# Scaled-residual rows (alpha times x1) for the accumulation buffer moved from the routing stage into the mixer's GpSimd tail, with the matching semaphore changes in both stages

A Trainium2 kernel in raw Bass, reviewed for correctness before it was run.

## The reference

~~~python
import jax, jax.numpy as jnp
from jax import lax
import numpy as np
D_MODEL = 1024
BATCH = 1
SEQ = 2048
DEPTH = 1
D_MIX = D_MODEL
D_MLSTM = D_MIX // 2
D_CONV = D_MIX - D_MLSTM
N_MLSTM_HEADS = 4
HEAD_DIM = D_MLSTM // N_MLSTM_HEADS
CONV_WIDTH = 3
CHUNK = 128
N_EXPERTS = 16
N_GROUPS = 4
EXPERTS_PER_GROUP = N_EXPERTS // N_GROUPS
TOP_K = 2
D_FF_EXPERT = D_MODEL // 2
EXPERT_BLOCK = 128
LN_EPS = 1e-5
ALPHA = (2 * DEPTH) ** 0.25
BETA = (8 * DEPTH) ** -0.25
OFF_Q = 0
OFF_K = OFF_Q + D_MLSTM
OFF_V = OFF_K + D_MLSTM
OFF_O = OFF_V + D_MLSTM
OFF_I = OFF_O + D_MLSTM
OFF_F = OFF_I + N_MLSTM_HEADS
OFF_B = OFF_F + N_MLSTM_HEADS
OFF_C = OFF_B + D_CONV
OFF_X = OFF_C + D_CONV
P_IN = OFF_X + D_CONV
kernel_name = "hybrid_mlstm_shortconv_grouped_moe_deepnorm"
def layer_norm(x, g, b):
    xf = x.astype(jnp.float32)
    mu = xf.mean(-1, keepdims=True)
    var = jnp.square(xf - mu).mean(-1, keepdims=True)
    return ((xf - mu) * lax.rsqrt(var + LN_EPS) * g.astype(jnp.float32) + b.astype(jnp.float32)).astype(x.dtype)
def mlstm_cell(q, k, v, i_pre, f_pre):
    b, s, h, dh = q.shape
    nc = s // CHUNK
    f32 = jnp.float32
    def chunks(t):
        return t.astype(f32).reshape(b, nc, CHUNK, h, -1).transpose(0, 3, 1, 2, 4)
    q = chunks(q)
    k = chunks(k) * (dh ** -0.5)
    v = chunks(v)
    ig = chunks(i_pre[..., None])[..., 0]
    logf = jax.nn.log_sigmoid(chunks(f_pre[..., None])[..., 0])
    a = jnp.cumsum(logf, axis=-1)
    g = a[..., -1]
    w_end = g[..., None] - a + ig
    m_loc = w_end.max(-1)
    e_end = jnp.exp(w_end - m_loc[..., None])
    c_loc = jnp.einsum('bhcsk,bhcsv->bhckv', k * e_end[..., None], v)
    n_loc = jnp.einsum('bhcs,bhcsk->bhck', e_end, k)
    def step(carry, xs):
        c_prev, n_prev, m_prev = carry
        c_l, n_l, m_l, g_c = xs
        m_new = jnp.maximum(g_c + m_prev, m_l)
        s_prev = jnp.exp(g_c + m_prev - m_new)
        s_loc = jnp.exp(m_l - m_new)
        c_new = s_prev[..., None, None] * c_prev + s_loc[..., None, None] * c_l
        n_new = s_prev[..., None] * n_prev + s_loc[..., None] * n_l
        return (c_new, n_new, m_new), (c_prev, n_prev, m_prev)
    init = (jnp.zeros((b, h, dh, dh), f32), jnp.zeros((b, h, dh), f32), jnp.zeros((b, h), f32))
    xs = (jnp.moveaxis(c_loc, 2, 0), jnp.moveaxis(n_loc, 2, 0), jnp.moveaxis(m_loc, 2, 0), jnp.moveaxis(g, 2, 0))
    _, (c_st, n_st, m_st) = lax.scan(step, init, xs)
    c_st = jnp.moveaxis(c_st, 0, 2)
    n_st = jnp.moveaxis(n_st, 0, 2)
    m_st = jnp.moveaxis(m_st, 0, 2)
    causal = jnp.tril(jnp.ones((CHUNK, CHUNK), dtype=bool))
    log_d = jnp.where(causal, a[..., :, None] - a[..., None, :] + ig[..., None, :], -jnp.inf)
    log_inter = a + m_st[..., None]
    m_out = jnp.maximum(log_inter, log_d.max(-1))
    dmat = jnp.exp(log_d - m_out[..., None])
    s_qk = jnp.einsum('bhcjd,bhcsd->bhcjs', q, k) * dmat
    e_inter = jnp.exp(log_inter - m_out)
    num = jnp.einsum('bhcjs,bhcsv->bhcjv', s_qk, v) + e_inter[..., None] * jnp.einsum('bhcjk,bhckv->bhcjv', q, c_st)
    den = s_qk.sum(-1) + e_inter * jnp.einsum('bhcjk,bhck->bhcj', q, n_st)
    h_t = num / jnp.maximum(jnp.abs(den), jnp.exp(-m_out))[..., None]
    return h_t.transpose(0, 2, 3, 1, 4).reshape(b, s, h, dh)
def hybrid_mixer(x, w_in, b_in, conv_w, mh_g, w_out):
    b, s, _ = x.shape
    p = x @ w_in + b_in
    q = p[..., OFF_Q:OFF_K].reshape(b, s, N_MLSTM_HEADS, HEAD_DIM)
    k = p[..., OFF_K:OFF_V].reshape(b, s, N_MLSTM_HEADS, HEAD_DIM)
    v = p[..., OFF_V:OFF_O].reshape(b, s, N_MLSTM_HEADS, HEAD_DIM)
    o = p[..., OFF_O:OFF_I]
    i_pre = p[..., OFF_I:OFF_F]
    f_pre = p[..., OFF_F:OFF_B]
    h = mlstm_cell(q, k, v, i_pre, f_pre)
    mu = h.mean(-1, keepdims=True)
    var = jnp.square(h - mu).mean(-1, keepdims=True)
    h = (h - mu) * lax.rsqrt(var + LN_EPS) * mh_g.astype(jnp.float32).reshape(N_MLSTM_HEADS, HEAD_DIM)
    y_m = (jax.nn.sigmoid(o.astype(jnp.float32)) * h.reshape(b, s, D_MLSTM)).astype(x.dtype)
    gate_b = p[..., OFF_B:OFF_C]
    gate_c = p[..., OFF_C:OFF_X]
    xc = p[..., OFF_X:P_IN]
    u = gate_c * xc
    conv = lax.conv_general_dilated(u, conv_w[:, None, :].astype(u.dtype), window_strides=(1,),
                                    padding=[(CONV_WIDTH - 1, 0)], dimension_numbers=('NWC', 'WIO', 'NWC'),
                                    feature_group_count=D_CONV)
    y_c = gate_b * conv
    return jnp.concatenate([y_m, y_c], axis=-1) @ w_out
def grouped_moe(x, router_w, router_b, w_gate, w_up, w_down):
    b, s, d = x.shape
    n = b * s
    xf = x.reshape(n, d)
    probs = jax.nn.softmax((xf @ router_w).astype(jnp.float32) + router_b.astype(jnp.float32), axis=-1)
    pg = probs.reshape(n, N_GROUPS, EXPERTS_PER_GROUP)
    grp = jnp.argmax(lax.top_k(pg, TOP_K)[0].sum(-1), axis=-1)
    in_grp = jnp.take_along_axis(pg, grp[:, None, None], axis=1)[:, 0]
    top_p, top_local = lax.top_k(in_grp, TOP_K)
    expert_idx = grp[:, None] * EXPERTS_PER_GROUP + top_local
    gates = top_p / top_p.sum(-1, keepdims=True)
    flat_e = expert_idx.reshape(-1)
    order = jnp.argsort(flat_e)
    e_sorted = flat_e[order]
    tok_sorted = order // TOP_K
    gate_sorted = gates.reshape(-1)[order]
    counts = jnp.bincount(flat_e, length=N_EXPERTS)
    padded = (counts + EXPERT_BLOCK - 1) // EXPERT_BLOCK * EXPERT_BLOCK
    pad_end = jnp.cumsum(padded)
    pad_start = pad_end - padded
    start = jnp.cumsum(counts) - counts
    dest = pad_start[e_sorted] + (jnp.arange(n * TOP_K) - start[e_sorted])
    n_blocks = (n * TOP_K + EXPERT_BLOCK - 1) // EXPERT_BLOCK + N_EXPERTS
    buf = jnp.zeros((n_blocks * EXPERT_BLOCK, d), x.dtype).at[dest].set(xf[tok_sorted])
    block_expert = jnp.minimum(
        jnp.searchsorted(pad_end, jnp.arange(n_blocks) * EXPERT_BLOCK, side='right'), N_EXPERTS - 1)
    def expert_block(args):
        xb, e = args
        hdn = jax.nn.silu(xb @ w_gate[e]) * (xb @ w_up[e])
        return hdn @ w_down[e]
    y_buf = lax.map(expert_block, (buf.reshape(n_blocks, EXPERT_BLOCK, d), block_expert)).reshape(-1, d)
    y = y_buf[dest] * gate_sorted[:, None].astype(x.dtype)
    return jnp.zeros_like(xf).at[tok_sorted].add(y).reshape(b, s, d)
def setup_inputs(seed: int = 0) -> dict:
    key = jax.random.key(seed)
    ks = jax.random.split(key, 16)
    f32 = jnp.float32
    x = jax.random.normal(ks[0], (BATCH, SEQ, D_MODEL), f32)
    col_scale = jnp.ones((P_IN,), f32).at[OFF_V:OFF_O].set(BETA).at[OFF_X:P_IN].set(BETA)
    w_in = jax.random.normal(ks[1], (DEPTH, D_MODEL, P_IN), f32) * (D_MODEL ** -0.5) * col_scale
    b_in = (0.02 * jax.random.normal(ks[2], (DEPTH, P_IN), f32)).at[:, OFF_F:OFF_B].add(
        jnp.linspace(3.0, 6.0, N_MLSTM_HEADS, dtype=f32))
    conv_w = jax.random.normal(ks[3], (DEPTH, CONV_WIDTH, D_CONV), f32) * (CONV_WIDTH ** -0.5)
    mh_norm_g = 1.0 + 0.02 * jax.random.normal(ks[4], (DEPTH, D_MLSTM), f32)
    w_out = jax.random.normal(ks[5], (DEPTH, D_MIX, D_MODEL), f32) * (D_MIX ** -0.5) * BETA
    ln_mix_g = 1.0 + 0.02 * jax.random.normal(ks[6], (DEPTH, D_MODEL), f32)
    ln_mix_b = 0.02 * jax.random.normal(ks[7], (DEPTH, D_MODEL), f32)
    router_w = jax.random.normal(ks[8], (D_MODEL, N_EXPERTS), f32) * (D_MODEL ** -0.5)
    router_b = 0.01 * jax.random.normal(ks[9], (N_EXPERTS,), f32)
    w_gate = jax.random.normal(ks[10], (DEPTH, N_EXPERTS, D_MODEL, D_FF_EXPERT), f32) * (D_MODEL ** -0.5)
    w_up = jax.random.normal(ks[11], (DEPTH, N_EXPERTS, D_MODEL, D_FF_EXPERT), f32) * (D_MODEL ** -0.5)
    w_down = jax.random.normal(ks[12], (DEPTH, N_EXPERTS, D_FF_EXPERT, D_MODEL), f32) * (D_FF_EXPERT ** -0.5) * BETA
    ln_moe_g = 1.0 + 0.02 * jax.random.normal(ks[13], (DEPTH, D_MODEL), f32)
    ln_moe_b = 0.02 * jax.random.normal(ks[14], (DEPTH, D_MODEL), f32)
    return {"x": x, "w_in": w_in, "b_in": b_in, "conv_w": conv_w, "mh_norm_g": mh_norm_g, "w_out": w_out,
            "ln_mix_g": ln_mix_g, "ln_mix_b": ln_mix_b, "router_w": router_w, "router_b": router_b,
            "w_gate": w_gate, "w_up": w_up, "w_down": w_down, "ln_moe_g": ln_moe_g, "ln_moe_b": ln_moe_b}
def reference(x, w_in, b_in, conv_w, mh_norm_g, w_out, ln_mix_g, ln_mix_b, router_w, router_b,
              w_gate, w_up, w_down, ln_moe_g, ln_moe_b):
    for l in range(DEPTH):
        mix = hybrid_mixer(x, w_in[l], b_in[l], conv_w[l], mh_norm_g[l], w_out[l])
        x = layer_norm(ALPHA * x + mix, ln_mix_g[l], ln_mix_b[l])
        ffn = grouped_moe(x, router_w, router_b, w_gate[l], w_up[l], w_down[l])
        x = layer_norm(ALPHA * x + ffn, ln_moe_g[l], ln_moe_b[l])
    return x
_drawn_inputs = setup_inputs
def setup_inputs(seed=0):
    import zlib
    import numpy as np
    out = dict(_drawn_inputs(seed))
    spreads = {}
    factors = {'mh_norm_g': 3.752, 'ln_moe_g': 2.744, 'ln_moe_b': 2.873}
    for name, (base, spread) in spreads.items():
        noise = np.random.default_rng([zlib.crc32(name.encode()), seed]).standard_normal(out[name].shape)
        drawn = base * np.exp(spread * noise) if base else spread * noise
        out[name] = __import__('jax').numpy.asarray(drawn.astype(out[name].dtype))
    for name, factor in factors.items():
        out[name] = (out[name] * factor).astype(out[name].dtype)
    return out
~~~

## The kernel before

This version passed the check below.

Parts that the change does not touch are left out, as marked.

~~~python
import concourse.bass as bass
from concourse import mybir
from contextlib import ExitStack
P = 128
F32 = mybir.dt.float32
F32R = mybir.dt.float32r
BF16 = mybir.dt.bfloat16
I32 = mybir.dt.int32
ALU = mybir.AluOpType
ACT = mybir.ActivationFunctionType
AX_ = mybir.AxisListType
LN_EPS = 1e-5
BANK = 512
MASKED = -1e30
LOWEST = -3e38
EXP_AND_LN = 6
def tensors(nc, ctx, stage):
    def sb(name, shape, dt=F32):
        return ctx.enter_context(nc.sbuf_tensor(f"{stage}_{name}", shape, dt))
    def ps(name, shape, dt=F32):
        return ctx.enter_context(nc.psum_tensor(f"{stage}_{name}", shape, dt))
    def sem(name):
        return ctx.enter_context(nc.semaphore(f"{stage}_{name}"))
    return sb, ps, sem
def wait_apart(engine, carrier, sem, value):
    engine.wait_ge(sem, value)
    engine.sem_inc(carrier, 1)
class Order:
    def __init__(self, engine, sem, per_turn, before=0):
        self.engine, self.sem, self.per_turn, self.before, self.n = engine, sem, per_turn, before, 0
    def step(self, instruction):
        self.n += 1
        instruction.then_inc(self.sem, 1)
    def due(self, turn=0):
        return self.sem, turn * self.per_turn + self.before + self.n
    def wait(self, turn=0):
        self.engine.wait_ge(*self.due(turn))
def mixer(nc, keep, x, w_in, b_in, conv_w, mh_g, w_out, ln_g, ln_b, x1_dram, alpha):
    S, D = x.shape
    DM = w_out.shape[0] // 2
    NH = 4
    DH = DM // NH
    TAPS = conv_w.shape[0]
    GT = BANK
    NG = S // GT
    NT = GT // P
    KC = D // P
    KH = KC // 2
    OFF_I = 4 * DM
    OFF_F = OFF_I + NH
    OFF_B = OFF_F + NH
    OFF_C = OFF_B + DM
    OFF_X = OFF_C + DM
    QB, KB, VB, OB, CB, XB, BB, OUT0, OUT1 = range(9)
    BLOCK_COL = {QB: 0, KB: DM, VB: 2 * DM, OB: 3 * DM, CB: OFF_C, XB: OFF_X, BB: OFF_B, OUT0: 0, OUT1: BANK}
    BY_CHANNEL = (QB, KB, CB, XB, BB)
    BY_ACT = (QB, CB)
    NB = 9
    ST = 2 * NB
    FULL = NB * NT
    N_ACT = len(BY_ACT) * NT
    N_DVE = FULL - N_ACT
    assert DH == P and D == 2 * BANK and DM == BANK and NT == NH and TAPS == 3
    W = DH + 1
    SLOT = {}
# ... lines 66 to 69 left out
    LAST_Y = 14
# ... lines 71 to 73 left out
    SIGMOID_STAGE = (8, 9, 11, 12)
    Y_CONV = 2 * BB + 1
# ... lines 76 to 82 left out
    with ctx:
        sb, ps, sem = tensors(nc, ctx, "mix")
        xTh, xTl = (sb(n, [P, KC, GT], F32R) for n in ("xT_high", "xT_low"))
        yTh, yTl = (sb(n, [P, KC, GT], F32R) for n in ("yT_high", "yT_low"))
        raw = sb("w_raw", [P, 2, KH, BANK])
        wh, wl = (sb(n, [P, 2, KH, BANK], F32R) for n in ("w_high", "w_low"))
        wgr = sb("w_gates_raw", [P, KC, 2 * NH])
        GC = 32 + NH
        wgh, wgl = (sb(n, [P, (KC - 1) * GC + P], F32R) for n in ("w_gates_high", "w_gates_low"))
        gates_h, gates_l = (w[:, 0:KC * GC].rearrange("p (c n) -> p c n", c=KC) for w in (wgh, wgl))
        qT = sb("qT", [P, NH, GT])
        kT = sb("kT", [P, NH, GT])
        V = sb("values", [P, NT, NH, W])
        OG = sb("o_gate", [P, NT, DM])
        CUR = keep.conv_or_residual
        CT = CUR[:, 0:NT * GT].rearrange("p (t n) -> p t n", t=NT)
        U = CUR[:, NT * GT:].rearrange("p (t n) -> p t n", t=NT)
        R = CUR[:, 0:NT * D].rearrange("p (t n) -> p t n", t=NT)
        lnb = keep.ln_bias
        halo = sb("u_halo", [P, NT, 2])
        XN = sb("x_rows", [P, 2, D])
        IG, FF, BR, CM = (sb(n, [NH, GT]) for n in ("row_i", "row_f", "row_b", "row_max"))
        MS = sb("row_m", [NH, NT + 1])
        GM = sb("row_g", [NH, NT])
        SPR = sb("row_decay", [NH, NT])
        ROWS = sb("rows", [P, GT])
        NAT = sb("columns", [P, NT, 4, NH])
        SPB = sb("decay", [P, NH, NT])
        DT = sb("decayed_scores", [P, NH, P])
        KE = sb("k_weighted", [P, NH, DH])
        YC = [a[:].rearrange("p h n -> p (h n)") for a in (DT, KE)]
        NU = sb("numerator", [P, NH, W])
        CS = sb("state", [P, NH, W])
# ... lines 116 to 144 left out
        stage_used = sem("stage_used")
        x_in = [sem(f"x_rows_in{k}") for k in range(2)]
        xt_ps = sem("xT_in_psum")
        xt_h = sem("xT_high_ready")
# ... lines 149 to 169 left out
        cl_ps = sem("chunk_state_in_psum")
        state_done = sem("state_updated")
        y_ps = sem("yT_in_psum")
        yh_done = sem("yT_high_ready")
        yl_done = sem("yT_low_ready")
        ych_done = sem("y_conv_high_ready")
        conv_done = sem("conv_group_done")
        first_x = [sem(f"first_rows_in{t}") for t in range(NT)]
        res_in = [sem(f"residual_in{t}") for t in range(NT)]
        lvar_done = sem("ln_var_ready")
        ln_gained = sem("ln_gain_applied")
        ln_done = sem("ln_normalised")
        x1_out = sem("x1_stored")
        dve_own = sem("dve_own")
        act_own = sem("act_own")
        pool_own = sem("pool_own")
        pool_idle = sem("pool_wait_carrier")
        dve_idle = sem("dve_wait_carrier")
        N_CONSTS = (6 + TAPS + 2 + 4) * 16
        def w_view(stage):
            b, half = stage // 2, stage % 2
            src = w_out if b >= OUT0 else w_in
            col = BLOCK_COL[b]
            return src[half * KH * P:(half + 1) * KH * P, col:col + BANK].rearrange("(c p) n -> p c n", p=P)
        def column(v):
# ... lines 195 to 197 left out
        def _(sp):
# ... lines 199 to 203 left out
            for t in range(NT):
                sp.dma_start(R[:, t], x[t * P:(t + 1) * P]).then_inc(first_x[t], 16)
            sp.dma_start(wgr[:], w_in[:, OFF_I:OFF_B].rearrange("(c p) n -> p c n", p=P)).then_inc(gates_w_in, 16)
            load_stage(0, 0, 0)
            for dst, off in ((bq, 0), (bk, DM), (bc_, OFF_C), (bx, OFF_X), (bb, OFF_B)):
                sp.dma_start(dst[:], column(b_in[off:off + DM]), allow_slow_non_contiguous=True).then_inc(consts_in, 16)
            sp.dma_start(mhg[:], column(mh_g), allow_slow_non_contiguous=True).then_inc(consts_in, 16)
            for k in range(TAPS):
                sp.dma_start(cw[:, k, :], column(conv_w[k]), allow_slow_non_contiguous=True).then_inc(consts_in, 16)
            sp.dma_start(bi[:], b_in[OFF_I:OFF_F].rearrange("(h a) -> h a", a=1)).then_inc(consts_in, 16)
            sp.dma_start(bf[:], b_in[OFF_F:OFF_B].rearrange("(h a) -> h a", a=1)).then_inc(consts_in, 16)
            for dst, v in ((bv, b_in[2 * DM:3 * DM]), (bo, b_in[3 * DM:4 * DM]), (lng, ln_g), (lnb, ln_b)):
                sp.dma_start(dst[:], v.partition_broadcast(P)).then_inc(consts_in, 16)
            with sp.Fori(0, NG) as g:
                for stage in range(1, ST):
                    load_stage(g, stage, 0)
                load_stage(g, 0, 1)
        POOL_TURN = NT
        @block.gpsimd
        def _(pool):
            own = Order(pool, pool_own, POOL_TURN)
            pool.memset(ident[:], 0.0).then_inc(consts_made, 1)
            pool.memset(mask[:], 0.0).then_inc(consts_made, 1)
            pool.memset(sel[:], 0.0).then_inc(consts_made, 1)
            pool.memset(identb[:], 0.0).then_inc(consts_made, 1)
            pool.wait_ge(consts_made, 4)
            for t in (ident, identb):
                pool.affine_select(out=t[:], in_=t[:], compare_op=ALU.not_equal, fill=1.0, base=0,
                                   pattern=[[-1, P]], channel_multiplier=1).then_inc(consts_made, 1)
            pool.affine_select(out=mask[:], in_=mask[:], compare_op=ALU.is_ge, fill=MASKED, base=0,
# ... lines 234 to 237 left out
            def loads(g):
                def load_next(t):
                    row = (g + 1) % NG * GT + t * P
                    pool.dma_start(XN[:, t % 2], x[bass.ds(row, P)]).then_inc(x_in[t % 2], 16)
                wait_apart(pool, pool_idle, xt_ps, g * NT + NT)
                for t in range(2):
                    load_next(t)
                wait_apart(pool, pool_idle, conv_done, (g + 1) * NT)
                for t in range(NT):
                    pool.dma_start(R[:, t], x[bass.ds(g * GT + t * P, P)]).then_inc(res_in[t], 16)
                for t in range(2, NT):
                    wait_apart(pool, pool_idle, xt_ps, g * NT + NT + t - 1)
                    load_next(t)
            with pool.Fori(0, NG - 1) as g:
                loads(g)
                for t in range(NT):
                    pool.wait_ge(ln_done, g * NT + t + 1)
                    own.step(pool.tensor_tensor(R[:, t], R[:, t], lnb[:], ALU.add))
                    wait_apart(pool, pool_idle, *own.due(g))
                    row = g * GT + t * P
                    pool.dma_start(x1_dram[bass.ds(row, P)], R[:, t]).then_inc(x1_out, 16)
            assert own.n == POOL_TURN
            loads(NG - 1)
            pool.wait_ge(x1_out, (NG - 1) * NT * 16)
            for k in range(2):
                pool.wait_ge(x_in[k], NG * NT // 2 * 16)
        ACT_TURN = 1 + NT + 2 + 2 * NT
        @block.scalar
        def _(act):
            own = Order(act, act_own, ACT_TURN)
            def split_stage(g, stage, after):
                n = g * ST + stage + after * ST
                use = g * NB + stage // 2 + after * NB
                act.wait_ge(raw_in[stage % 2], (use + 1) * 16)
                if stage % 2:
                    act.wait_ge(acc_full, g * FULL + stage // 2 * NT + after * FULL)
                else:
                    act.wait_ge(stage_used, use)
                act.activation(wh[:, stage % 2], raw[:, stage % 2], ACT.Copy).then_inc(split_h, 1)
            def take(g, stage, tiles):
                b = stage // 2
                if b not in BY_ACT or stage % 2 == 0:
                    if b == BB and stage % 2:
                        for t in tiles:
                            act.wait_ge(dve_out, g * N_DVE + dve_count(BB) * NT + t + 1)
                            act.activation(yTh[:, NH + t], YC[t % 2], ACT.Copy).then_inc(ych_done, 1)
                    return
                for t in tiles:
                    act.wait_ge(acc_full, g * FULL + b * NT + t + 1)
                    if b == QB:
                        act.activation(qT[:, t], acc[t][:], ACT.Identity, bias=bq[:, t:t + 1]).then_inc(act_out, 1)
                    else:
                        if t == 0:
                            act.wait_ge(x1_out, g * NT * 16)
                        act.activation(CT[:, t], acc[t][:], ACT.Identity, bias=bc_[:, t:t + 1]).then_inc(act_out, 1)
            def xt_tile(g, t, after):
                act.wait_ge(xt_ps, g * NT + t + 1 + after * NT)
                for k in range(2):
                    ins = act.activation(xTh[:, 4 * k:4 * k + 4, t * P:(t + 1) * P],
                                         aux[2 * (t % 2) + k][:].rearrange("p (c n) -> p c n", c=4), ACT.Copy)
                ins.then_inc(xt_h, 1)
            def sigmoid_o(g, t):
                act.wait_ge(dve_out, g * N_DVE + dve_count(OB) * NT + t + 1)
                own.step(act.activation(OG[:, t], OG[:, t], ACT.Exp, scale=-1.0))
                own.wait(g)
                own.step(act.activation(OG[:, t], OG[:, t], ACT.Ln, bias=1.0))
                own.wait(g)
                act.activation(OG[:, t], OG[:, t], ACT.Exp, scale=-1.0).then_inc(o_gate, 1)
            def extra(g, what, c):
                if what == "S1":
# ... lines 308 to 312 left out
                if what == "Y" or (what == "S1" and c > 0):
# ... lines 314 to 316 left out
                    for h in range(NH):
                        ins = act.activation(yTh[:, h, cy * P:(cy + 1) * P], a[:, h * P:(h + 1) * P],
                                             ACT.Copy, scale=mhg[:, h:h + 1])
                    ins.then_inc(yh_done, 1)
                if what == "S2":
                    act.wait_ge(num_ps, g * NT + c + 1)
                    act.wait_ge(y_ps, g * NT + c)
                    for h in range(NH):
                        o = (h % 2) * W
                        ins = act.activation(NU[:, h], aux[2 + h // 2][:, o:o + W], ACT.Copy,
                                             scale=NAT[:, c, 0, h:h + 1])
                    ins.then_inc(inter_done, 1)
                    act.wait_ge(var_done, g * NT + c + 1)
                    own.step(act.activation(rstd[:], mv[:, :, 1], ACT.Ln, bias=eps[:, 0:1]))
                    own.wait(g)
                    act.activation(rstd[:], rstd[:], ACT.Exp, scale=-0.5).then_inc(rs_done, 1)
                if what == "X":
                    xt_tile(g, c, 1)
# ... lines 335 to 340 left out
            act.wait_ge(gates_w_split, 2)
            act.activation(gates_h[:, :, 0:NH], wgr[:, :, 0:NH], ACT.Copy)
            act.activation(gates_h[:, :, 32:], wgr[:, :, NH:], ACT.Copy).then_inc(gates_w_split, 1)
            split_stage(0, 0, 0)
            act.wait_ge(dve_consts, 1)
            act.wait_ge(consts_in, N_CONSTS)
            with act.Fori(0, NG) as g:
                for stage in range(ST):
                    if stage == LAST_Y:
# ... lines 350 to 379 left out
                for t in range(NT):
                    act.wait_ge(ln_gained, g * NT + t + 1)
                    act.activation(R[:, t], R[:, t], ACT.Copy, scale=lrs[:, t:t + 1]).then_inc(ln_done, 1)
            assert own.n == ACT_TURN, own.n
        DVE_TURN = 58
        DVE_BEFORE = 0
        @block.vector
        def _(dve):
# ... lines 388 to 455 left out
            def extra(g, what, c):
# ... lines 457 to 473 left out
                if what == "S2":
# ... lines 475 to 492 left out
                    own.step(ins)
                    wait_apart(dve, dve_idle, *own.due(g))
                    for h in range(NH):
                        ins = dve.bn_aggr(mv[:, h], stat[:, h])
# ... lines 497 to 532 left out
            with dve.Fori(0, NG) as g:
                for stage in range(ST):
# ... lines 535 to 603 left out
                    take(g, stage, range(early.stop, NT))
                wait_apart(dve, dve_idle, *own.due(g))
                for t in range(NT):
                    ins = dve.bn_aggr(lmv[:, t], lstat[:, t])
# ... lines 608 to 614 left out
        def _(pe):
# ... lines 616 to 641 left out
            def xt_tile(g, t, after):
                n = g * NT + t + after * NT
                if after:
                    rows = XN[:, t % 2]
                    pe.wait_ge(x_in[t % 2], (g * (NT // 2) + t // 2 + 1) * 16)
                    if t == 0:
                        pe.wait_ge(yl_done, g * NT + NT)
# ... lines 649 to 732 left out
def route(nc, keep, x1_dram, acc_dram, router_w, router_b, w_gate, w_up, w_down, n_groups, alpha):
    S, D = x1_dram.shape
    NE = router_w.shape[1]
    PG = NE // n_groups
    NT = S // P
    KC = D // P
    NBW = keep.gather.shape[1]
    TOP = 2
    PAIR = 2 * P
    NP = S // PAIR
    MB = KC * PAIR // BANK
    ctx = ExitStack()
    with ctx:
        sb, ps, sem = tensors(nc, ctx, "route")
        X = sb("x1_rows", [P, 4, D])
        AX = sb("alpha_x1", [P, 4, D])
        XTh, XTl = (sb(n, [P, 2, KC, PAIR], F32R) for n in ("x1T_high", "x1T_low"))
        RW = sb("router_w", [P, KC, NE])
        RWh, RWl = (sb(n, [P, KC, P], F32R) for n in ("router_w_high", "router_w_low"))
        RB = sb("router_b", [NE, 1])
        LT = sb("logitsT", [NE, S])
        LG = sb("logits", [P, NT * NE])
        rows = sb("per_token", [P, 10, NT])
        HI, LO = (sb(n, [P, NT * n_groups, 2]) for n in ("pair_high", "pair_low"))
# ... lines 757 to 763 left out
        LOH = sb("slot_one_hot", [P, TOP * NT, P])
        RH = sb("block_one_hot", [P, TOP * NT, 2, NBW])
        BE = sb("block_over", [1, NBW, NE])
# ... lines 767 to 776 left out
        tokp1 = sb("token_plus_1", [P, NT])
        dump = sb("dump_row", [P, 1])
        ii = sb("iota_int", [P, P], I32)
        zero = sb("zero_rows", [P, D])
        pt = [ps(f"xT{k}", [P, BANK]) for k in range(MB)]
        plg = ps("logits_psum", [P, BANK])
        pcs = [ps(f"counts{k}", [P, BANK]) for k in range(2)]
        psl = ps("slots_psum", [P, BANK])
        x_in = [sem(f"x1_in{k}") for k in range(4)]
        w_in = sem("router_in")
        rw_zero, rw_high, rw_low = sem("router_w_padded"), sem("router_w_high_ready"), sem("router_w_low_ready")
        ax_done = sem("alpha_x1_ready")
        ax_out = [sem(f"alpha_x1_stored{k}") for k in range(4)]
        late_done, late_out = sem("late_tile_done"), sem("late_x1_stored")
        made = sem("iotas_made")
        t_ps = sem("x1T_in_psum")
        t_hi = sem("x1T_high_ready")
        t_lo = sem("x1T_low_ready")
        l_ps = sem("logitsT_in_psum")
        l_done = sem("logitsT_taken")
        lg_ps = sem("logits_in_psum")
        centred = sem("logits_centred")
        expd = sem("exp_ready")
        m_done = sem("choices_ready")
        c_ps = sem("counts_in_psum")
        oh_done = sem("one_hots_ready")
        s_ps = sem("slots_in_psum")
        zero_out = sem("dump_rows_zeroed")
        own_sem = sem("dve_own")
        pool_sem = sem("pool_own")
        sp_idle = sem("sp_wait_carrier")
        block = ctx.enter_context(nc.Block())
        @block.sync
        def _(sp):
            for t in range(2):
                sp.dma_start(X[:, t], x1_dram[t * P:(t + 1) * P]).then_inc(x_in[t], 16)
            sp.dma_start(RW[:], router_w.rearrange("(c p) n -> p c n", p=P)).then_inc(w_in, 16)
            sp.dma_start(RB[:], router_b.rearrange("(e a) -> e a", a=1)).then_inc(w_in, 16)
            for t in range(2, 4):
                sp.dma_start(X[:, t], x1_dram[t * P:(t + 1) * P]).then_inc(x_in[t], 16)
            with sp.Fori(1, NT // 4 - 1) as q:
                for t in range(4):
                    wait_apart(sp, sp_idle, t_ps, q * (2 * MB) + (t // 2 - 1) * MB)
                    sp.wait_ge(ax_done, q * 4 + t - 3)
                    sp.dma_start(X[:, t], x1_dram[bass.ds(q * 4 * P + t * P, P)]).then_inc(x_in[t], 16)
            sp.wait_ge(late_out, 4 * 16)
            for t in range(4):
                sp.wait_ge(t_ps, (NT // 2 - 2 + t // 2 - 1) * MB)
                sp.wait_ge(ax_done, NT - 7 + t)
                sp.dma_start(X[:, t], x1_dram[S - (4 - t) * P:S - (3 - t) * P]).then_inc(x_in[t], 16)
            for part in range(3):
                load_part(sp, keep, part, w_gate[0:1], w_up[0:1], w_down[0:1], keep.first_in)
            sp.wait_ge(made, 1)
            sp.dma_start(acc_dram[S:S + P], zero[:]).then_inc(zero_out, 16)
            sp.wait_ge(zero_out, 16)
        @block.gpsimd
        def _(pool):
            for t in (RWh, RWl):
                pool.memset(t[:].bitcast(F32), 0.0).then_inc(rw_zero, 1)
            late = keep.conv_or_residual[:, 0:4 * D].rearrange("p (t n) -> p t n", t=4)
            for t in range(4):
                pool.tensor_tensor(late[:, t], late[:, t], keep.ln_bias[:], ALU.add).then_inc(late_done, 1)
                pool.wait_ge(late_done, t + 1)
                row = S - (4 - t) * P
                pool.dma_start(x1_dram[row:row + P], late[:, t]).then_inc(late_out, 16)
            pool.memset(zero[:], 0.0).then_inc(made, 1)
            own = Order(pool, pool_sem, 0)
# ... lines 844 to 860 left out
            own.step(pool.affine_select(out=tri[:], in_=ones[:], compare_op=ALU.is_gt, fill=0.0, base=0,
                                        pattern=[[1, P]], channel_multiplier=-1))
            own.wait()
            pool.sem_inc(made, 1)
        @block.scalar
        def _(act):
            act.wait_ge(w_in, 32)
            act.wait_ge(rw_zero, 2)
            act.activation(RWh[:, :, 0:NE], RW[:], ACT.Copy).then_inc(rw_high, 1)
            with act.Fori(0, NP // 2) as q:
                for k in range(2):
                    p = 2 * q + k
                    for t in range(2):
                        act.wait_ge(x_in[2 * k + t], (q + 1) * 16)
                        act.wait_ge(ax_out[2 * k + t], q * 16)
                        act.activation(AX[:, 2 * k + t], X[:, 2 * k + t], ACT.Copy, scale=alpha).then_inc(ax_done, 1)
                        act.wait_ge(ax_done, p * 2 + t + 1)
                        act.dma_start(acc_dram[bass.ds(p * PAIR + t * P, P)], AX[:, 2 * k + t]).then_inc(ax_out[2 * k + t], 16)
                    act.wait_ge(l_ps, p - 1 if k else q * 2)
                    for m in range(MB):
                        act.wait_ge(t_ps, p * MB + m + 1)
                        act.activation(XTh[:, k, 2 * m:2 * m + 2], pt[m][:].rearrange("p (c n) -> p c n", c=2),
                                       ACT.Copy).then_inc(t_hi, 1)
            act.wait_ge(centred, 1)
            act.activation(LG[:], LG[:], ACT.Exp).then_inc(expd, 1)
            for t in range(4):
                act.wait_ge(ax_out[t], NP // 2 * 16)
        @block.tensor
        def _(pe):
            def transposes(p, k, use, first):
                for t in range(2):
                    pe.wait_ge(x_in[2 * k + t], (use + 1) * 16)
                for m in range(MB):
                    if not first:
                        pe.wait_ge(t_lo, (p - 1) * MB + m + 1)
                    for c in (2 * m, 2 * m + 1):
                        for t in range(2):
                            o = (c % 2) * PAIR + t * P
                            ins = pe.transpose(pt[m][:, o:o + P], X[:, 2 * k + t, c * P:(c + 1) * P], keep.ident[:])
                    ins.then_inc(t_ps, 1)
            def logits(p, k, first):
                if not first:
                    pe.wait_ge(l_done, p)
                out = plg[:, 0:PAIR]
                for c in range(KC):
                    if c % 2 == 0:
                        pe.wait_ge(t_lo, p * MB + c // 2 + 1)
                    pe.matmul(out, RWh[:, c], XTh[:, k, c], start=(c == 0), stop=False)
                    pe.matmul(out, RWh[:, c], XTl[:, k, c], start=False, stop=False)
# ... lines 910 to 914 left out
            logits(0, 0, True)
            with pe.Fori(0, NP // 2 - 1) as q:
                transposes(2 * q + 2, 0, q + 1, False)
                logits(2 * q + 1, 1, False)
                transposes(2 * q + 3, 1, q + 1, False)
                logits(2 * q + 2, 0, False)
            logits(NP - 1, 1, False)
            pe.wait_ge(l_done, NP)
            for t in range(NT):
                ins = pe.transpose(pt[0][:, t * NE:(t + 1) * NE], LT[:, t * P:(t + 1) * P], keep.ident[0:NE, 0:NE])
# ... lines 925 to 936 left out
        def _(dve):
            own = Order(dve, own_sem, 0)
            def do(instruction):
                own.step(instruction)
                own.wait()
            dve.wait_ge(w_in, 32)
            dve.wait_ge(rw_high, 1)
            dve.tensor_tensor(RWl[:, :, 0:NE], RW[:], RWh[:, :, 0:NE].bitcast(F32), ALU.subtract).then_inc(rw_low, 1)
            def low(p, k):
                for m in range(MB):
                    dve.wait_ge(t_hi, p * MB + m + 1)
                    sl = (slice(None), k, slice(2 * m, 2 * m + 2))
                    dve.tensor_tensor(XTl[sl], pt[m][:].rearrange("p (c n) -> p c n", c=2), XTh[sl].bitcast(F32),
                                      ALU.subtract).then_inc(t_lo, 1)
            def take(p):
                dve.wait_ge(l_ps, p + 1)
                cols = bass.ds(p * PAIR, PAIR)
                dve.tensor_scalar(LT[:, cols], plg[0:NE, 0:PAIR], RB[:, 0:1], None, ALU.add)\
                   .then_inc(l_done, 1)
            low(0, 0)
# ... lines 957 to 1072 left out
def load_part(engine, keep, part, w_gate, w_up, w_down, sem):
    D, F = w_gate.shape[1], w_gate.shape[2]
# ... lines 1075 to 1083 left out
def experts(nc, keep, x1_dram, acc_dram, w_gate, w_up, w_down):
    D = x1_dram.shape[1]
    NE, _, F = w_gate.shape
    KC = D // P
    FC = F // P
    NBLK = keep.gather.shape[1] - 2
    NGU, NDN = KC // 2, FC // 2
    NPAIR = NGU + NDN
    assert F == BANK and D == 2 * BANK and NBLK % 2 == 1
    ctx = ExitStack()
    with ctx:
# ... lines 1095 to 1097 left out
        X = sb("x_rows", [P, 2, D])
# ... lines 1099 to 1102 left out
        Y = sb("y_rows", [P, 2, D])
# ... lines 1104 to 1118 left out
        other_in, first_ready, last_index = sem("other_first_in"), sem("first_weights_in"), sem("last_index_ready")
        dve_own, pool_own, pool_idle = sem("dve_own"), sem("pool_own"), sem("pool_wait_carrier")
        def entry(engine, row, b):
            return engine.value_load(keep.table[0:1, row, bass.ds(b, 1)], min_val=0, max_val=(NE - 1, 1, NE, NE, 1, NBLK // 2)[row])
        def last_block(engine):
# ... lines 1124 to 1147 left out
        def _(pool):
            POOL_TURN = 4
            own = Order(pool, pool_own, POOL_TURN, 3)
            def gather(b, k):
                pool.indirect_dma_start(out=X[:, k], out_offset=None, in_=x1_dram,
                                        in_offset=bass.IndirectOffsetOnAxis(ap=gi[:, k:k + 1], axis=0))\
                    .then_inc(x_in[k], 16)
            def scatter(k):
                pool.indirect_dma_start(out=acc_dram, out_offset=bass.IndirectOffsetOnAxis(ap=si[:, k:k + 1], axis=0),
                                        in_=Y[:, k], in_offset=None, compute_op=ALU.add).then_inc(added, 16)
            for k in range(2):
                pool.tensor_copy(gi[:, k:k + 1], keep.gather[:, k:k + 1]).then_inc(pool_own, 1)
# ... lines 1160 to 1166 left out
            with pool.Fori(0, NBLK // 2) as j:
                on = entry(pool, 4, 2 * j + 1)
                with pool.If(on):
                    for i in range(2):
# ... lines 1171 to 1173 left out
                        own.step(pool.tensor_copy(gi[:, k:k + 1], keep.gather[:, bass.ds(b + 2, 1)]))
                        wait_apart(pool, pool_idle, *own.due(j))
                        gather(b + 2, k)
                        wait_apart(pool, y_free, added, (b - 1) * 16)
                        own.step(pool.tensor_copy(si[:, 1 - k:2 - k], keep.scatter[:, bass.ds(b - 1, 1)]))
                        pool.wait_ge(y_act, b)
                        pool.wait_ge(y_dve, b)
                        wait_apart(pool, pool_idle, *own.due(j))
                        scatter(1 - k)
            half = entry(pool, 5, 0)
            last = 2 * half
            wait_apart(pool, y_free, added, last * 16)
            pool.tensor_copy(si[:, 0:1], keep.scatter[:, bass.ds(last, 1)]).then_inc(last_index, 1)
            pool.wait_ge(last_index, 1)
            wait_apart(pool, pool_idle, y_act, last + 1)
            wait_apart(pool, pool_idle, y_dve, last + 1)
            scatter(0)
            wait_apart(pool, pool_idle, added, (last + 1) * 16)
            wait_apart(pool, pool_idle, x_in[0], (half + 2) * 16)
            wait_apart(pool, pool_idle, x_in[1], (half + 1) * 16)
            assert own.n == POOL_TURN
        @block.scalar
        def _(act):
# ... lines 1197 to 1202 left out
            def split(b, n, pairs, free):
                for u in pairs:
# ... lines 1205 to 1209 left out
                    if free:
                        if gu:
                            act.wait_ge(gu_used, (b - 1) * NGU + u + 1)
                        else:
                            act.wait_ge(dn_used, (b - 1) * NDN + u - NGU + 1)
                    act.activation(wh[:, u], raw[:, u], ACT.Copy).then_inc(gu_h if gu else dn_h, 1)
            def hidden(b):
                act.wait_ge(gu_used, (b + 1) * NGU)
# ... lines 1218 to 1220 left out
            def y_half(b, k):
                act.wait_ge(dn_used, (b + 1) * NDN)
                act.wait_ge(y_free, b)
                act.activation(Y[:, k, 0:BANK], py[0][:], ACT.Copy,
                               scale=keep.gate[:, bass.ds(b, 1)]).then_inc(y_act, 1)
            def hT_high(b):
                act.wait_ge(ht_ps, b + 1)
                act.activation(hTh[:], ph[:].rearrange("p (c n) -> p c n", c=FC), ACT.Copy).then_inc(hh_done, 1)
            split(0, 0, range(2), False)
            x_high(0, 0)
# ... lines 1231 to 1258 left out
        def _(dve):
            DVE_TURN = 2
# ... lines 1261 to 1329 left out
        def _(pe):
# ... lines 1331 to 1334 left out
            def turn_x(b, k, use):
                pe.wait_ge(x_in[k], (use + 1) * 16)
                if not isinstance(b, int) or b:
                    pe.wait_ge(xl_done, b)
# ... lines 1339 to 1391 left out
def final_norm(nc, acc_dram, ln_g, ln_b, out):
    S, D = out.shape
    TT = 2
    SL = 4
    TURNS = S // (TT * P)
    assert TURNS % SL == 0
    ctx = ExitStack()
    with ctx:
        sb, ps, sem = tensors(nc, ctx, "norm")
        R = sb("rows", [P, SL, TT, D])
        O = sb("normed", [P, SL, TT, D])
# ... lines 1403 to 1416 left out
        def _(sp):
            def load(turn):
                for k in range(TT):
                    if turn >= SL:
                        sp.wait_ge(n_done, (turn - SL) * TT + k + 1)
                    row = (turn * TT + k) * P
                    sp.dma_start(R[:, turn % SL, k], acc_dram[row:row + P]).then_inc(r_in[turn % SL][k], 16)
            def store(turn):
                for k in range(TT):
                    sp.wait_ge(o_done, turn * TT + k + 1)
                    row = (turn * TT + k) * P
                    sp.dma_start(out[row:row + P], O[:, turn % SL, k]).then_inc(stored[turn % SL], 16)
            load(0)
            for v, dst in ((ln_g, lng), (ln_b, lnb)):
# ... lines 1431 to 1437 left out
            for s in range(SL):
                sp.wait_ge(stored[s], TURNS // SL * TT * 16)
        @block.scalar
        def _(act):
# ... lines 1442 to 1445 left out
            with act.Fori(0, TURNS // SL) as j:
                for s in range(SL):
                    act.wait_ge(var_done, SL * j + s + 1)
                    own.step(act.activation(rstd[:, s], mv[:, s, :, 1], ACT.Ln, bias=eps[:, 0:1]))
                    own.wait(j)
                    own.step(act.activation(rstd[:, s], rstd[:, s], ACT.Exp, scale=-0.5))
                    own.step(act.activation(shift[:, s], mv[:, s, :, 0], ACT.Copy, scale=-1.0))
                    own.wait(j)
                    for k in range(TT):
                        ins = act.activation(shift[:, s, k:k + 1], shift[:, s, k:k + 1], ACT.Copy,
                                             scale=rstd[:, s, k:k + 1])
                    own.step(ins)
                    own.wait(j)
                    act.wait_ge(stored[s], j * (TT * 16))
                    for k in range(TT):
                        act.activation(O[:, s, k], R[:, s, k], ACT.Identity, bias=shift[:, s, k:k + 1],
                                       scale=rstd[:, s, k:k + 1]).then_inc(n_done, 1)
            assert own.n == own.per_turn
        @block.vector
# ... lines 1465 to 1500 left out
def hybrid_layer(nc, x, w_in, b_in, conv_w, mh_g, w_out, ln_mix_g, ln_mix_b, router_w, router_b,
                 w_gate, w_up, w_down, ln_moe_g, ln_moe_b, out, alpha, n_groups):
    S, D = x.shape
    NE = router_w.shape[1]
    most = (2 * S + NE * (P - 1)) // P
    x1_dram = nc.dram_tensor("x1", [S, D], F32, kind="Internal").ap()
    acc_dram = nc.dram_tensor("gathered", [S + P, D], F32, kind="Internal").ap()
    ctx = ExitStack()
    with ctx:
        sb, ps, sem = tensors(nc, ctx, "kept")
        keep = Kept()
        keep.ident = sb("identity", [P, P])
        keep.conv_or_residual = sb("conv_or_residual", [P, 4 * (2 * BANK + 2)])
        keep.ln_bias = sb("ln_bias", [P, D])
        keep.first_in = sem("first_weights_in")
        mixer(nc, keep, x, w_in, b_in, conv_w, mh_g, w_out, ln_mix_g, ln_mix_b, x1_dram, alpha)
        keep.gather = sb("slot_gather_row", [P, most + 2], I32)
        keep.scatter = sb("slot_scatter_row", [P, most + 2], I32)
        keep.gate = sb("slot_gate", [P, most + 2])
        keep.table = sb("block_table", [1, 6, most + 2], I32)
        keep.raw = sb("w_raw", [P, (D + w_gate.shape[2]) // (2 * P), 2, D])
        route(nc, keep, x1_dram, acc_dram, router_w, router_b, w_gate, w_up, w_down, n_groups, alpha)
        experts(nc, keep, x1_dram, acc_dram, w_gate, w_up, w_down)
        final_norm(nc, acc_dram, ln_moe_g, ln_moe_b, out)
_STACKED = ("w_in", "b_in", "conv_w", "mh_norm_g", "w_out", "ln_mix_g", "ln_mix_b")
_SHARED = ("router_w", "router_b")
_EXPERT = ("w_gate", "w_up", "w_down", "ln_moe_g", "ln_moe_b")
N_EXPERT_GROUPS = 4
def kernel(**inputs):
# ... lines 1530 to 1534 left out
    x = _np.asarray(inputs["x"])
    depth = inputs["w_in"].shape[0]
    assert x.shape[0] == 1 and depth == 1
    arrays, args = {}, []
    for name in ("x",) + _STACKED + _SHARED + _EXPERT:
# ... lines 1540 to 1544 left out
        args.append(nc.dram_tensor(f"in_{name}", a.shape, _mybir.dt.from_np(a.dtype), kind="ExternalInput").ap())
    out = nc.dram_tensor("out_x", x.shape[1:], _mybir.dt.from_np(x.dtype), kind="ExternalOutput").ap()
    hybrid_layer(nc, *args, out, alpha=(2 * depth) ** 0.25, n_groups=N_EXPERT_GROUPS)
    r = _run(nc, [arrays], core_ids=[0])
    return _np.asarray(r.results[0]["out_x"]).reshape(x.shape)
~~~

## The change

The expert accumulator must start as alpha times x1. Routing used to scale every tile on ScalarE and store it. Now GpSimd in the mixer scales the normalised rows in place after storing them to `x1_dram`, then stores them to `acc_dram`, for all groups but the last. Routing's ScalarE scales only the last four tiles, which frees its main loop and relaxes the reload waits on SP.

~~~diff
--- before.py
+++ after.py
@@ -34,9 +34,9 @@
     def due(self, turn=0):
         return self.sem, turn * self.per_turn + self.before + self.n
     def wait(self, turn=0):
         self.engine.wait_ge(*self.due(turn))
-def mixer(nc, keep, x, w_in, b_in, conv_w, mh_g, w_out, ln_g, ln_b, x1_dram, alpha):
+def mixer(nc, keep, x, w_in, b_in, conv_w, mh_g, w_out, ln_g, ln_b, x1_dram, acc_dram, alpha):
     S, D = x.shape
     DM = w_out.shape[0] // 2
     NH = 4
     DH = DM // NH
@@ -178,9 +178,9 @@
         res_in = [sem(f"residual_in{t}") for t in range(NT)]
         lvar_done = sem("ln_var_ready")
         ln_gained = sem("ln_gain_applied")
         ln_done = sem("ln_normalised")
-        x1_out = sem("x1_stored")
+        x1_out, xa_out = sem("x1_stored"), sem("alpha_x1_stored")
         dve_own = sem("dve_own")
         act_own = sem("act_own")
         pool_own = sem("pool_own")
         pool_idle = sem("pool_wait_carrier")
@@ -217,9 +217,9 @@
             with sp.Fori(0, NG) as g:
                 for stage in range(1, ST):
                     load_stage(g, stage, 0)
                 load_stage(g, 0, 1)
-        POOL_TURN = NT
+        POOL_TURN = 2 * NT
         @block.gpsimd
         def _(pool):
             own = Order(pool, pool_own, POOL_TURN)
             pool.memset(ident[:], 0.0).then_inc(consts_made, 1)
@@ -255,11 +255,17 @@
                     own.step(pool.tensor_tensor(R[:, t], R[:, t], lnb[:], ALU.add))
                     wait_apart(pool, pool_idle, *own.due(g))
                     row = g * GT + t * P
                     pool.dma_start(x1_dram[bass.ds(row, P)], R[:, t]).then_inc(x1_out, 16)
+                for t in range(NT):
+                    wait_apart(pool, pool_idle, x1_out, (g * NT + t + 1) * 16)
+                    own.step(pool.tensor_scalar(R[:, t], R[:, t], alpha, None, ALU.mult))
+                    wait_apart(pool, pool_idle, *own.due(g))
+                    pool.dma_start(acc_dram[bass.ds(g * GT + t * P, P)], R[:, t]).then_inc(xa_out, 16)
             assert own.n == POOL_TURN
             loads(NG - 1)
-            pool.wait_ge(x1_out, (NG - 1) * NT * 16)
+            for stored in (x1_out, xa_out):
+                pool.wait_ge(stored, (NG - 1) * NT * 16)
             for k in range(2):
                 pool.wait_ge(x_in[k], NG * NT // 2 * 16)
         ACT_TURN = 1 + NT + 2 + 2 * NT
         @block.scalar
@@ -287,9 +293,9 @@
                     if b == QB:
                         act.activation(qT[:, t], acc[t][:], ACT.Identity, bias=bq[:, t:t + 1]).then_inc(act_out, 1)
                     else:
                         if t == 0:
-                            act.wait_ge(x1_out, g * NT * 16)
+                            act.wait_ge(xa_out, g * NT * 16)
                         act.activation(CT[:, t], acc[t][:], ACT.Identity, bias=bc_[:, t:t + 1]).then_inc(act_out, 1)
             def xt_tile(g, t, after):
                 act.wait_ge(xt_ps, g * NT + t + 1 + after * NT)
                 for k in range(2):
@@ -785,9 +791,9 @@
         x_in = [sem(f"x1_in{k}") for k in range(4)]
         w_in = sem("router_in")
         rw_zero, rw_high, rw_low = sem("router_w_padded"), sem("router_w_high_ready"), sem("router_w_low_ready")
         ax_done = sem("alpha_x1_ready")
-        ax_out = [sem(f"alpha_x1_stored{k}") for k in range(4)]
+        ax_out = sem("alpha_x1_stored")
         late_done, late_out = sem("late_tile_done"), sem("late_x1_stored")
         made = sem("iotas_made")
         t_ps = sem("x1T_in_psum")
         t_hi = sem("x1T_high_ready")
@@ -803,9 +809,8 @@
         s_ps = sem("slots_in_psum")
         zero_out = sem("dump_rows_zeroed")
         own_sem = sem("dve_own")
         pool_sem = sem("pool_own")
-        sp_idle = sem("sp_wait_carrier")
         block = ctx.enter_context(nc.Block())
         @block.sync
         def _(sp):
             for t in range(2):
@@ -815,15 +820,13 @@
             for t in range(2, 4):
                 sp.dma_start(X[:, t], x1_dram[t * P:(t + 1) * P]).then_inc(x_in[t], 16)
             with sp.Fori(1, NT // 4 - 1) as q:
                 for t in range(4):
-                    wait_apart(sp, sp_idle, t_ps, q * (2 * MB) + (t // 2 - 1) * MB)
-                    sp.wait_ge(ax_done, q * 4 + t - 3)
+                    sp.wait_ge(t_ps, q * (2 * MB) + (t // 2 - 1) * MB)
                     sp.dma_start(X[:, t], x1_dram[bass.ds(q * 4 * P + t * P, P)]).then_inc(x_in[t], 16)
             sp.wait_ge(late_out, 4 * 16)
             for t in range(4):
                 sp.wait_ge(t_ps, (NT // 2 - 2 + t // 2 - 1) * MB)
-                sp.wait_ge(ax_done, NT - 7 + t)
                 sp.dma_start(X[:, t], x1_dram[S - (4 - t) * P:S - (3 - t) * P]).then_inc(x_in[t], 16)
             for part in range(3):
                 load_part(sp, keep, part, w_gate[0:1], w_up[0:1], w_down[0:1], keep.first_in)
             sp.wait_ge(made, 1)
@@ -869,23 +872,22 @@
             act.activation(RWh[:, :, 0:NE], RW[:], ACT.Copy).then_inc(rw_high, 1)
             with act.Fori(0, NP // 2) as q:
                 for k in range(2):
                     p = 2 * q + k
-                    for t in range(2):
-                        act.wait_ge(x_in[2 * k + t], (q + 1) * 16)
-                        act.wait_ge(ax_out[2 * k + t], q * 16)
-                        act.activation(AX[:, 2 * k + t], X[:, 2 * k + t], ACT.Copy, scale=alpha).then_inc(ax_done, 1)
-                        act.wait_ge(ax_done, p * 2 + t + 1)
-                        act.dma_start(acc_dram[bass.ds(p * PAIR + t * P, P)], AX[:, 2 * k + t]).then_inc(ax_out[2 * k + t], 16)
                     act.wait_ge(l_ps, p - 1 if k else q * 2)
                     for m in range(MB):
                         act.wait_ge(t_ps, p * MB + m + 1)
                         act.activation(XTh[:, k, 2 * m:2 * m + 2], pt[m][:].rearrange("p (c n) -> p c n", c=2),
                                        ACT.Copy).then_inc(t_hi, 1)
             act.wait_ge(centred, 1)
             act.activation(LG[:], LG[:], ACT.Exp).then_inc(expd, 1)
             for t in range(4):
-                act.wait_ge(ax_out[t], NP // 2 * 16)
+                act.wait_ge(x_in[t], NT // 4 * 16)
+                act.activation(AX[:, t], X[:, t], ACT.Copy, scale=alpha).then_inc(ax_done, 1)
+                act.wait_ge(ax_done, t + 1)
+                row = S - (4 - t) * P
+                act.dma_start(acc_dram[row:row + P], AX[:, t]).then_inc(ax_out, 16)
+            act.wait_ge(ax_out, 4 * 16)
         @block.tensor
         def _(pe):
             def transposes(p, k, use, first):
                 for t in range(2):
@@ -1512,9 +1514,9 @@
         keep.ident = sb("identity", [P, P])
         keep.conv_or_residual = sb("conv_or_residual", [P, 4 * (2 * BANK + 2)])
         keep.ln_bias = sb("ln_bias", [P, D])
         keep.first_in = sem("first_weights_in")
-        mixer(nc, keep, x, w_in, b_in, conv_w, mh_g, w_out, ln_mix_g, ln_mix_b, x1_dram, alpha)
+        mixer(nc, keep, x, w_in, b_in, conv_w, mh_g, w_out, ln_mix_g, ln_mix_b, x1_dram, acc_dram, alpha)
         keep.gather = sb("slot_gather_row", [P, most + 2], I32)
         keep.scatter = sb("slot_scatter_row", [P, most + 2], I32)
         keep.gate = sb("slot_gate", [P, most + 2])
         keep.table = sb("block_table", [1, 6, most + 2], I32)
~~~

## The check

The check is the build for the chip, then a run in the instruction-level simulator with its race detector on. The run must end, and the outputs must be finite and agree with the reference within bounds. The ways it can end:

A. it passes
B. a data race: two accesses to the same memory (SBUF, PSUM or DRAM) that nothing orders, a PSUM bank conflict among them
C. a semaphore race: a wait that different increments can meet, or an increment or clear that is not ordered with a wait and can change what the wait sees
D. deadlock or hang: instructions wait on each other for ever, whether the build finds the cycle, the simulator stops, or the run times out
E. NaN or inf turns up in an output or on the way
F. wrong values: finite, but they differ from the reference by more than the check allows
G. a read of memory that was never written or still holds another tile's data, or an access out of bounds
H. the build refuses the kernel: no space, an operand or instruction that the hardware rules do not allow, or a check of the builder such as low-precision accumulation
I. the chip stops the program with an error

## The review, before the run

**Mixer, R between the two stores (least trusted).** In each trip GpSimd issues four stores `pool.dma_start(x1_dram[...], R[:, t]).then_inc(x1_out, 16)`. Between them it waits only on `ln_done` and on its own add, never on an earlier store. The new loop then runs `wait_apart(pool, pool_idle, x1_out, (g * NT + t + 1) * 16)` and overwrites `R[:, t]` with `pool.tensor_scalar(R[:, t], R[:, t], alpha, ...)`.

At g=0 the thresholds are 16, 32, 48 and 64, and all four stores may be in flight on the one semaphore. The Trainium skill's page "DMA: Bandwidth & Descriptors" says each of the 16 engines posts its own +1, and that two DMAs in flight on one semaphore can fill each other's count. Four increments from each of the four stores make 16 while store 0 is still reading `R[:, 0]`. A later store that finished first would also make 16.

Only t=3 waits for a total (64, 128, 192). The t=0, 1 and 2 waits of all three trips, nine in all, can be met by different increments. Being on one GpSimd queue does not settle it, because by that page nothing orders DMAs across the 16 engines.

The old `x1_out` waits were whole-group totals: `g * NT * 16` on ScalarE and `(NG - 1) * NT * 16` at the end. Elsewhere, several transfers waited for singly have their own semaphores: `first_x[t]`, `res_in[t]`, `x_in[t % 2]`, and the old `ax_out[k]`. The same hole leaves DMA read against GpSimd write unordered, so a data-race report is the alternative form. If the simulator treats the queue as FIFO, the values are right and it passes.

**Closed: GpSimd's own order.** `POOL_TURN = 2 * NT` = 8. The adds are steps 1–4 and the multiplies 5–8. `own.due(g)` = 8g+n, and the assertion holds. Each multiply is waited for before its store.

**Closed: reuse of CUR.** CT and U overlay R. ScalarE now waits `xa_out >= g * NT * 16` before the first CT tile, which is a total: 0, 64, 128, 192. The last of the `xa_out` stores follows the t=3 total on `x1_out`, so both sets of readers are finished. U's writers are in left-out code. They presumably follow CT through `act_out`, and no visible DVE line waits on `x1_out`. `loads` refills R only after `conv_done`, downstream of CT.

**Closed: progress in the mixer.** The new waits depend on `ln_done` and on stores already issued. ScalarE needs group g−1's `xa_out` only in trip g, after its own `ln_done` increments. No cycle appears.

**Closed: end of the mixer.** GpSimd waits 192 on both `x1_out` and `xa_out`: three trips, four stores, 16 each. `acc_dram` is allocated before `mixer` and passed to it.

**Closed: route, X reload.** MB = 4. For t=0,1 the wait is 8q−4, meaning pair 2q−2 is transposed. For t=2,3 it is 8q, meaning pair 2q−1. The final loads wait for 20 and 24, pairs 4 and 5. ScalarE no longer reads X in its loop, so dropping the `ax_done` waits is sound. PE waits for each `x_in[t]` value before the next load can be issued.

**Closed: route, last group.** Each `x_in[t]` receives 1+2+1 loads, 64, matching `NT // 4 * 16`. X is not reloaded afterwards. Rows `S - (4 - t) * P` match SP's last loads and complement the mixer's three groups. `ax_done` is waited for before each AX store. `ax_out` is shared by four stores but waited on only at the total of 64.

**Closed: numerics and build.** The multiplication is fp32 with the same alpha. GpSimd touches only SBUF here, shapes are [128, 1024], and `tensor_scalar` uses the form already used on the Vector engine. One semaphore is added in the mixer and four are dropped in route.

Chances: A 22%, B 11%, C 60%, D 2%, E 0.5%, F 1.5%, G 1%, H 1.5%, I 0.5%.

Forecast: C

## The result

The version failed with a semaphore race.

~~~text
SemaphoreRace: Pool (I-292) waits for semaphore $154 mix_x1_stored >= 16, which can be met by Pool (I-263) (incremented it to 16) and also by Pool (I-288) (incremented it to 64): on hardware the wait may pass after either.
~~~

## The repair

A later version passed the same check. Against the failing version:

~~~diff
--- before.py
+++ after.py
@@ -250,20 +250,20 @@
                     load_next(t)
             with pool.Fori(0, NG - 1) as g:
                 loads(g)
                 for t in range(NT):
                     pool.wait_ge(ln_done, g * NT + t + 1)
                     own.step(pool.tensor_tensor(R[:, t], R[:, t], lnb[:], ALU.add))
                     wait_apart(pool, pool_idle, *own.due(g))
                     row = g * GT + t * P
                     pool.dma_start(x1_dram[bass.ds(row, P)], R[:, t]).then_inc(x1_out, 16)
+                wait_apart(pool, pool_idle, x1_out, (g + 1) * NT * 16)
                 for t in range(NT):
-                    wait_apart(pool, pool_idle, x1_out, (g * NT + t + 1) * 16)
                     own.step(pool.tensor_scalar(R[:, t], R[:, t], alpha, None, ALU.mult))
                     wait_apart(pool, pool_idle, *own.due(g))
                     pool.dma_start(acc_dram[bass.ds(g * GT + t * P, P)], R[:, t]).then_inc(xa_out, 16)
             assert own.n == POOL_TURN
             loads(NG - 1)
             for stored in (x1_out, xa_out):
                 pool.wait_ge(stored, (NG - 1) * NT * 16)
             for k in range(2):
                 pool.wait_ge(x_in[k], NG * NT // 2 * 16)
~~~

## Why

**The fault.** In each of its three trips GpSimd issues four stores that all count on one semaphore: `pool.dma_start(x1_dram[bass.ds(row, P)], R[:, t]).then_inc(x1_out, 16)`. No store waits for the one before it. GpSimd waits only for `ln_done` and for its own add, so the four can be in flight together.

The added loop then tries to wait for them singly: `wait_apart(pool, pool_idle, x1_out, (g * NT + t + 1) * 16)`. With NT = 4, the thresholds at g = 0 are 16, 32, 48 and 64. The code takes 16 to mean that the store of `R[:, 0]` has finished. A count of 16 only says that 16 increments have arrived from any of the four stores.

**The message.** Of the waits on `x1_out`, only g = 0, t = 0 has the value 16, so I-292 is that wait. The store that raises the count to 16 is the first of the trip (I-263), and the one that raises it to 64 is the fourth (I-288). Both are issued before the wait, and no wait in the code orders their completions. The checker counts the fourth's 16 as able to release a wait meant for the first; by the skill page's account, single increments that different engines post for different stores can also add up to 16.

The same arithmetic applies to t = 1 and t = 2 and to the later trips. Nine of the twelve waits ask for a partial count. Only t = 3 asks for everything issued so far: 64, 128 and 192. The tool reported one wait and did not list the others.

The wait guards a real reuse. The next call, `pool.tensor_scalar(R[:, t], R[:, t], alpha, None, ALU.mult)`, overwrites the rows that the `x1_dram` store may still be reading.

**The repair.** It deletes the wait inside the loop and puts one in front of it: `wait_apart(pool, pool_idle, x1_out, (g + 1) * NT * 16)`. The values are 64, 128 and 192, the sum of all increments issued by then. No smaller set of the stores issued so far can reach that sum. The next trip's stores come later in GpSimd's program, behind this wait, so they cannot contribute to it.

This cures the fault and does more than silence the check. Every read of R by the four stores is over before the first multiply starts. The price is that the first multiply waits for all four stores instead of one.

The repair consists of those two lines. `wait_apart` increments only the carrier `pool_idle`, so `POOL_TURN = 2 * NT` and `own.due(g)` keep their counts.

The `xa_out` waits on ScalarE, the shorter waits on SP in the routing stage and the last four tiles on ScalarE stay as they were. The repaired version passes with them, so they did not cause the failure.

**Not settled.** The run does not show whether wrong values would have resulted, or whether the checker would also have reported the unordered read and write of R. One semaphore per tile, in the manner of `res_in[t]`, would keep the waits single; not run.

## On a chip

The fault could do harm on a chip: GpSimd could scale `R[:, t]` while its store is still reading it, and parts of `x1_dram` could then hold alpha times x1; nothing in the code would report it. This rests on the code and on the Trainium skill's page "DMA: Bandwidth & Descriptors", which says that DMAs in flight on one semaphore can fill each other's count and reports stale reads from it on trn2. No chip run of this kernel is shown.

## The review in hindsight

The review was right in both letter and place. The deciding step was to compare each threshold with the total issued so far: "Only t=3 waits for a total (64, 128, 192)", so the other three waits of each trip can be met by different increments.

It also refused to let the single GpSimd queue stand in for a completion order. The comparison with the old code helped: the earlier `x1_out` waits were whole-group totals, and the transfers it listed as waited for singly had their own semaphores.

It left 22% on a pass in case the simulator treated the queue as FIFO. The message shows that the checker does not rely on such an order for these stores. Of the parts it closed, the step counts, the CUR overlay, the X reloads and the last four tiles are borne out by the repaired version, which passes with them unchanged.

## What to carry to other kernels

When a change adds a wait on a semaphore that several DMAs share, compare the threshold with the sum of all increments that can have been issued by the time the wait is met. If it is smaller and several of those DMAs, one that the wait counts and one that it does not, may be in flight together, increments of different ones can meet it, even when one engine issued them all on one queue. Check whether the wait asks for the full sum, with later increments issued only behind it, or whether each transfer in flight that is waited for singly has its own semaphore; a semaphore reused in later trips needs the same comparison. A semaphore that was safe under whole-group waits is not thereby safe for per-tile waits.
